# First feed-forward block: one more gate unit moved into the opening schedule, with its PSUM bank, preloaded weights and bank rotation

A Trainium2 kernel in Tile, reviewed for correctness before it was run.

## The reference

~~~python
import math
import jax, jax.numpy as jnp
from jax import lax
import numpy as np
D_MODEL = 1024
BATCH = 1
SEQ = 512
DEPTH = 1
HEAD_DIM = 64
BLK = 128
RMS_EPS = 1e-6
NSA_HEADS = 8
NSA_KV_GROUPS = 2
NSA_CMP_LEN = 32
NSA_CMP_STRIDE = 16
NSA_CMP_HIDDEN = 256
NSA_SLC_LEN = 64
NSA_N_SEL = 16
NSA_WINDOW = 512
DIL_CONFIGS = ((128, 1), (512, 4), (2048, 16))
DIL_HEADS_PER_GROUP = 4
DIL_HEADS = DIL_HEADS_PER_GROUP * len(DIL_CONFIGS)
D_FF = ((8 * D_MODEL // 3 + 127) // 128) * 128
Q_NSA = NSA_HEADS * HEAD_DIM
KV_NSA = NSA_KV_GROUPS * HEAD_DIM
GATE_NSA = NSA_HEADS * 3
QKV_DIL = DIL_HEADS * HEAD_DIM
IN_DIM = Q_NSA + 6 * KV_NSA + GATE_NSA + 3 * QKV_DIL + 2 * D_MODEL
DIL_OUT = DIL_HEADS_PER_GROUP * HEAD_DIM
kernel_name = "hybrid_nsa_dilated_macaron_block"
def rms_norm(x, g):
    xf = x.astype(jnp.float32)
    y = xf * lax.rsqrt(jnp.mean(xf * xf, axis=-1, keepdims=True) + RMS_EPS)
    return (y * g.astype(jnp.float32)).astype(x.dtype)
def swiglu(x, w_gate, w_up, w_down):
    return (jax.nn.silu(x @ w_gate) * (x @ w_up)) @ w_down
def alibi_slopes(n):
    return jnp.asarray(2.0 ** (-8.0 * np.arange(1, n + 1) / n), dtype=jnp.float32)
def masked_softmax(s, mask):
    s = jnp.where(mask, s, -jnp.inf)
    m = jnp.max(s, axis=-1, keepdims=True)
    m = jnp.where(jnp.isfinite(m), m, 0.0)
    p = jnp.exp(s - m)
    den = jnp.maximum(jnp.sum(p, axis=-1, keepdims=True), 1e-30)
    return p / den, (m + jnp.log(den))[..., 0]
def banded_attention(q, k, v, n_prev, max_back, step, slopes):
    N, L, H, hd = q.shape
    G = k.shape[2]
    rep = H // G
    nb = L // BLK
    W = (n_prev + 1) * BLK
    qb = q.reshape(N, nb, BLK, G, rep, hd)
    def windows(t):
        tp = jnp.pad(t, ((0, 0), (n_prev * BLK, 0), (0, 0), (0, 0))).reshape(N, nb + n_prev, BLK, G, hd)
        return jnp.concatenate([tp[:, j:j + nb] for j in range(n_prev + 1)], axis=2)
    kw, vw = windows(k), windows(v)
    s = jnp.einsum('nbqgrd,nbkgd->nbgrqk', qb, kw, preferred_element_type=jnp.float32) * hd ** -0.5
    diff = (jnp.arange(BLK)[:, None] + n_prev * BLK) - jnp.arange(W)[None, :]
    key_abs = jnp.arange(nb)[:, None] * BLK - n_prev * BLK + jnp.arange(W)[None, :]
    s = s - slopes.reshape(G, rep)[:, :, None, None] * (diff * step).astype(jnp.float32)
    mask = ((diff >= 0) & (diff <= max_back))[None, None, None, None] & (key_abs >= 0)[None, :, None, None, None, :]
    p, lse = masked_softmax(s, mask)
    o = jnp.einsum('nbgrqk,nbkgd->nbqgrd', p.astype(v.dtype), vw).reshape(N, L, H, hd)
    lse = lse.transpose(0, 1, 4, 2, 3).reshape(N, L, H)
    return o, lse
def nsa_attention(q, k_cmp, v_cmp, k_slc, v_slc, k_win, v_win, gates,
                  pe_k, w_ck1, w_ck2, pe_v, w_cv1, w_cv2):
    B, S, H, hd = q.shape
    G = NSA_KV_GROUPS
    rep = H // G
    scale = hd ** -0.5
    slopes = alibi_slopes(H)
    sl_gr = slopes.reshape(G, rep)
    pos = jnp.arange(S)
    qg = q.reshape(B, S, G, rep, hd)
    n_cmp = (S - NSA_CMP_LEN) // NSA_CMP_STRIDE + 1
    blk_idx = jnp.arange(n_cmp)[:, None] * NSA_CMP_STRIDE + jnp.arange(NSA_CMP_LEN)[None, :]
    def compress(t, pe, w1, w2):
        tb = t[:, blk_idx] + pe[None, None, :, None, :]
        tb = tb.transpose(0, 1, 3, 2, 4).reshape(B, n_cmp, G, NSA_CMP_LEN * hd)
        return jax.nn.gelu(tb @ w1) @ w2
    kc = compress(k_cmp, pe_k, w_ck1, w_ck2)
    vc = compress(v_cmp, pe_v, w_cv1, w_cv2)
    cmp_end = jnp.arange(n_cmp) * NSA_CMP_STRIDE + NSA_CMP_LEN - 1
    dist_c = pos[:, None] - cmp_end[None, :]
    s_c = jnp.einsum('bsgrd,bcgd->bgrsc', qg, kc, preferred_element_type=jnp.float32) * scale
    s_c = s_c - sl_gr[:, :, None, None] * dist_c.astype(jnp.float32)
    p_cmp, _ = masked_softmax(s_c, dist_c >= 0)
    o_cmp = jnp.einsum('bgrsc,bcgd->bsgrd', p_cmp.astype(vc.dtype), vc).reshape(B, S, H, hd)
    n_slc = S // NSA_SLC_LEN
    c_start = jnp.arange(n_cmp) * NSA_CMP_STRIDE
    s_start = jnp.arange(n_slc) * NSA_SLC_LEN
    overlap = jnp.clip(jnp.minimum(c_start[:, None] + NSA_CMP_LEN, s_start[None, :] + NSA_SLC_LEN)
                       - jnp.maximum(c_start[:, None], s_start[None, :]), 0, None).astype(jnp.float32) / NSA_CMP_LEN
    imp = jnp.einsum('bgrsc,cj->bsgj', p_cmp, overlap)
    jb = jnp.arange(n_slc)[None, :]
    own = (pos // NSA_SLC_LEN)[:, None]
    forced = (jb == 0) | (jb == own) | (jb == own - 1)
    valid = jb * NSA_SLC_LEN <= pos[:, None]
    imp = jnp.where(forced[None, :, None, :], jnp.inf, jnp.where(valid[None, :, None, :], imp, -jnp.inf))
    n_sel = min(NSA_N_SEL, n_slc)
    _, sel = lax.top_k(imp, n_sel)
    kb = k_slc.reshape(B, n_slc, NSA_SLC_LEN, G, hd).transpose(0, 3, 1, 2, 4)
    vb = v_slc.reshape(B, n_slc, NSA_SLC_LEN, G, hd).transpose(0, 3, 1, 2, 4)
    nqb = S // BLK
    bi = jnp.arange(B)[:, None, None, None]
    gi = jnp.arange(G)[None, :, None, None]
    n_keys = n_sel * NSA_SLC_LEN
    def slc_block(args):
        qblk, selblk, qpos = args
        idx = selblk.transpose(0, 2, 1, 3)
        kg = kb[bi, gi, idx].reshape(B, G, BLK, n_keys, hd)
        vg = vb[bi, gi, idx].reshape(B, G, BLK, n_keys, hd)
        kpos = (idx[..., None] * NSA_SLC_LEN + jnp.arange(NSA_SLC_LEN)).reshape(B, G, BLK, n_keys)
        dist = qpos[None, None, :, None] - kpos
        s = jnp.einsum('bqgrd,bgqkd->bgrqk', qblk, kg, preferred_element_type=jnp.float32) * scale
        s = s - sl_gr[None, :, :, None, None] * dist[:, :, None].astype(jnp.float32)
        p, _ = masked_softmax(s, (dist >= 0)[:, :, None])
        return jnp.einsum('bgrqk,bgqkd->bqgrd', p.astype(vg.dtype), vg)
    xs = (qg.reshape(B, nqb, BLK, G, rep, hd).swapaxes(0, 1),
          sel.reshape(B, nqb, BLK, G, n_sel).swapaxes(0, 1),
          pos.reshape(nqb, BLK))
    o_slc = lax.map(slc_block, xs).swapaxes(0, 1).reshape(B, S, H, hd)
    o_win, _ = banded_attention(q, k_win, v_win, NSA_WINDOW // BLK, NSA_WINDOW - 1, 1, slopes)
    g = jax.nn.sigmoid(gates)
    return g[..., 0:1] * o_cmp + g[..., 1:2] * o_slc + g[..., 2:3] * o_win
def dilated_attention(q, k, v):
    B, S, _, hd = q.shape
    hpg = DIL_HEADS_PER_GROUP
    slopes = alibi_slopes(DIL_HEADS).reshape(len(DIL_CONFIGS), hpg)
    outs, lses = [], []
    for gidx, (window, dil) in enumerate(DIL_CONFIGS):
        Lp = -(-S // (dil * BLK)) * dil * BLK
        Ls = Lp // dil
        def strided(t):
            t = jnp.pad(t[:, :, gidx * hpg:(gidx + 1) * hpg], ((0, 0), (0, Lp - S), (0, 0), (0, 0)))
            return t.reshape(B, Ls, dil, hpg, hd).transpose(0, 2, 1, 3, 4).reshape(B * dil, Ls, hpg, hd)
        o, lse = banded_attention(strided(q), strided(k), strided(v), 1, window // dil, dil, slopes[gidx])
        outs.append(o.reshape(B, dil, Ls, hpg, hd).transpose(0, 2, 1, 3, 4).reshape(B, Lp, hpg, hd)[:, :S])
        lses.append(lse.reshape(B, dil, Ls, hpg).transpose(0, 2, 1, 3).reshape(B, Lp, hpg)[:, :S])
    w = jax.nn.softmax(jnp.stack(lses), axis=0)
    o = jnp.sum(w[..., None] * jnp.stack(outs).astype(jnp.float32), axis=0)
    return o.astype(q.dtype)
def token_mixer(h, w_in, pe_k, w_ck1, w_ck2, pe_v, w_cv1, w_cv2, w_nsa_o, w_dil_o, w_mix_out):
    B, S, _ = h.shape
    proj = h @ w_in
    sizes = [Q_NSA, 6 * KV_NSA, GATE_NSA, 3 * QKV_DIL, 2 * D_MODEL]
    q_n, kv_n, g_n, qkv_d, merge = jnp.split(proj, np.cumsum(sizes)[:-1].tolist(), axis=-1)
    q_n = q_n.reshape(B, S, NSA_HEADS, HEAD_DIM)
    kv_n = kv_n.reshape(B, S, 6, NSA_KV_GROUPS, HEAD_DIM)
    g_n = g_n.reshape(B, S, NSA_HEADS, 3)
    o_nsa = nsa_attention(q_n, kv_n[:, :, 0], kv_n[:, :, 1], kv_n[:, :, 2], kv_n[:, :, 3],
                          kv_n[:, :, 4], kv_n[:, :, 5], g_n, pe_k, w_ck1, w_ck2, pe_v, w_cv1, w_cv2)
    qkv_d = qkv_d.reshape(B, S, 3, DIL_HEADS, HEAD_DIM)
    o_dil = dilated_attention(qkv_d[:, :, 0], qkv_d[:, :, 1], qkv_d[:, :, 2])
    y_nsa = o_nsa.reshape(B, S, Q_NSA) @ w_nsa_o
    y_dil = o_dil.reshape(B, S, DIL_OUT) @ w_dil_o
    g_a, g_b = jnp.split(merge, 2, axis=-1)
    y = jax.nn.sigmoid(g_a) * y_nsa + jax.nn.sigmoid(g_b) * y_dil
    return y @ w_mix_out
def setup_inputs(seed: int = 0) -> dict:
    key = jax.random.key(seed)
    ks = iter(jax.random.split(key, 32))
    def w(shape, fan_in):
        return jax.random.normal(next(ks), (DEPTH,) + shape, jnp.float32) * fan_in ** -0.5
    def gain():
        return 1.0 + 0.01 * jax.random.normal(next(ks), (DEPTH, D_MODEL), jnp.float32)
    inp = {}
    inp["x"] = jax.random.normal(next(ks), (BATCH, SEQ, D_MODEL), jnp.float32)
    inp["ffn1_pre"] = gain()
    inp["ffn1_post"] = gain()
    inp["ffn1_w_gate"] = w((D_MODEL, D_FF), D_MODEL)
    inp["ffn1_w_up"] = w((D_MODEL, D_FF), D_MODEL)
    inp["ffn1_w_down"] = w((D_FF, D_MODEL), D_FF)
    inp["mix_pre"] = gain()
    inp["mix_post"] = gain()
    inp["w_in"] = w((D_MODEL, IN_DIM), D_MODEL)
    inp["nsa_pe_k"] = 0.1 * jax.random.normal(next(ks), (DEPTH, NSA_CMP_LEN, HEAD_DIM), jnp.float32)
    inp["nsa_w_ck1"] = w((NSA_CMP_LEN * HEAD_DIM, NSA_CMP_HIDDEN), NSA_CMP_LEN * HEAD_DIM)
    inp["nsa_w_ck2"] = w((NSA_CMP_HIDDEN, HEAD_DIM), NSA_CMP_HIDDEN)
    inp["nsa_pe_v"] = 0.1 * jax.random.normal(next(ks), (DEPTH, NSA_CMP_LEN, HEAD_DIM), jnp.float32)
    inp["nsa_w_cv1"] = w((NSA_CMP_LEN * HEAD_DIM, NSA_CMP_HIDDEN), NSA_CMP_LEN * HEAD_DIM)
    inp["nsa_w_cv2"] = w((NSA_CMP_HIDDEN, HEAD_DIM), NSA_CMP_HIDDEN)
    inp["w_nsa_o"] = w((Q_NSA, D_MODEL), Q_NSA)
    inp["w_dil_o"] = w((DIL_OUT, D_MODEL), DIL_OUT)
    inp["w_mix_out"] = w((D_MODEL, D_MODEL), D_MODEL)
    inp["ffn2_pre"] = gain()
    inp["ffn2_post"] = gain()
    inp["ffn2_w_gate"] = w((D_MODEL, D_FF), D_MODEL)
    inp["ffn2_w_up"] = w((D_MODEL, D_FF), D_MODEL)
    inp["ffn2_w_down"] = w((D_FF, D_MODEL), D_FF)
    return inp
def reference(x, ffn1_pre, ffn1_post, ffn1_w_gate, ffn1_w_up, ffn1_w_down,
              mix_pre, mix_post, w_in, nsa_pe_k, nsa_w_ck1, nsa_w_ck2,
              nsa_pe_v, nsa_w_cv1, nsa_w_cv2, w_nsa_o, w_dil_o, w_mix_out,
              ffn2_pre, ffn2_post, ffn2_w_gate, ffn2_w_up, ffn2_w_down):
    for l in range(DEPTH):
        h = rms_norm(x, ffn1_pre[l])
        x = x + 0.5 * rms_norm(swiglu(h, ffn1_w_gate[l], ffn1_w_up[l], ffn1_w_down[l]), ffn1_post[l])
        h = rms_norm(x, mix_pre[l])
        y = token_mixer(h, w_in[l], nsa_pe_k[l], nsa_w_ck1[l], nsa_w_ck2[l], nsa_pe_v[l],
                        nsa_w_cv1[l], nsa_w_cv2[l], w_nsa_o[l], w_dil_o[l], w_mix_out[l])
        x = x + rms_norm(y, mix_post[l])
        h = rms_norm(x, ffn2_pre[l])
        x = x + 0.5 * rms_norm(swiglu(h, ffn2_w_gate[l], ffn2_w_up[l], ffn2_w_down[l]), ffn2_post[l])
    return x
_drawn_inputs = setup_inputs
def setup_inputs(seed=0):
    import zlib
    import numpy as np
    out = dict(_drawn_inputs(seed))
    spreads = {}
    factors = {'ffn1_pre': 6.258,
     'ffn1_post': 8.0,
     'mix_pre': 5.249,
     'mix_post': 47.695,
     'nsa_pe_k': 8.0,
     'ffn2_pre': 64.0,
     'ffn2_post': 64.0,
     'nsa_pe_v': 8.0}
    for name, (base, spread) in spreads.items():
        noise = np.random.default_rng([zlib.crc32(name.encode()), seed]).standard_normal(out[name].shape)
        drawn = base * np.exp(spread * noise) if base else spread * noise
        out[name] = __import__('jax').numpy.asarray(drawn.astype(out[name].dtype))
    for name, factor in factors.items():
        out[name] = (out[name] * factor).astype(out[name].dtype)
    return out
~~~

## The kernel before

This version passed the check below.

Parts that the change does not touch are left out, as marked.

~~~python
from contextlib import ExitStack
import concourse.bass as bass
import concourse.tile as tile
from concourse import mybir
from concourse.masks import make_identity
F32 = mybir.dt.float32
F32R = mybir.dt.float32r
BF16 = mybir.dt.bfloat16
I32 = mybir.dt.int32
AF = mybir.ActivationFunctionType
OP = mybir.AluOpType
AX = mybir.AxisListType
PSUM = bass.MemoryType.PSUM
P = 128
D = 1024
S = 512
KT = D // P
NT = S // P
DFF = 2816
NF = DFF // P
MIX_TAIL = 8
BUSY = 12
OPEN, SCALED = 2, 6
GATES_AHEAD = 4
LAG = 2
EPS = 1e-6
NCMP = 31
FILL = 1e36
FLOOR = 1e32
C_Q, C_KC, C_VC, C_KS, C_VS, C_KW, C_VW, C_G = 0, 512, 640, 768, 896, 1024, 1152, 1280
C_QD, C_KD, C_VD, C_GA = 1304, 2072, 2840, 3608
SLOTS = dict(x=8, Q=4, KA=4, KB=4, V=4, CP=4, W=2, SP=11, PT=8, of=2, ring=3, CB=1)
ACT_TAGS = dict(E=["Q"] * 4 + ["KA"] * 4 + ["KB"] * 4 + ["x"] * 8 + ["of"] * 2, X=["SP"] * 11,
                O=["PT"] * 8 + ["W"] * 2 + ["CB"], Y=["CP"] * 4 + ["V"] * 2)
SPLIT_TAGS = dict(X=["Q"] * 4 + ["KA"] * 2, O=["V"] * 2 + ["KA"] * 2 + ["KB"] * 4 + ["SP"] * 11 + ["PT"] * 3,
                  Y=["PT"] * 5 + ["W"] * 2 + ["CB"] + ["Q"] * 4)
HOLD_TAGS = ["W"] * 2 + ["Q"] * 4 + ["KA"] * 2 + ["V"] * 2 + ["CB", "ring"]
PS_BUFS = dict(S=3, T=2, V=1, F=2)
PS_TAGS = [t for t in PS_BUFS for _ in range(PS_BUFS[t])]
AFTER_FFN, AFTER_MIX = ("SS", "FF", "SS", "TT"), ("SS", "TT", "FF", "SV")
class Layer:
    def __init__(self, ctx, tc, a):
        self.tc, self.nc, self.a = tc, tc.nc, a
        self.pool = ctx.enter_context(tc.tile_pool(name="sb", bufs=1))
        self.psum = ctx.enter_context(tc.tile_pool(name="ps", bufs=1, space=PSUM))
        self.nps = 0
        self.consts()
    def slot(self, tag, dt=F32, shape=(P, S)):
        return self.pool.tile(list(shape), dt, name=tag + "_s", tag=tag, bufs=SLOTS[tag])
    def sbt(self, tag, shape, dt=F32, bufs=1):
        return self.pool.tile(list(shape), dt, name=tag + "_t", tag=tag, bufs=bufs)
    def bank(self, tag=None):
        if tag is None:
            tag = PS_TAGS[self.nps % 8]
            self.nps += 1
        return self.psum.tile([P, S], F32, name="pb_" + tag, tag="p" + tag, bufs=PS_BUFS[tag])
    def consts(self):
# ... lines 58 to 62 left out
    def raw(self, src, shape):
        r = self.pool.tile([P] + list(shape), F32, name="raw", tag="raw", bufs=3)
        self.nc.sync.dma_start(r, src)
        return r
    def wpair(self, shape):
# ... lines 68 to 71 left out
        for tag in ("whi", "wlo"):
            w = self.pool.tile([P, 1024], F32R, name=tag, tag=tag, bufs=3)[:, :n]
# ... lines 74 to 80 left out
    def wslots(self, src, tag):
# ... lines 82 to 87 left out
        return out
    def ktiles(self, w):
        return [[v[:, k] for k in range(KT)] for v in w]
    def wsplit(self, src, shape):
        hi, lo = self.wpair(shape)
        self.split(hi, lo, src)
        return hi, lo
    def mm3(self, out, lhi, llo, rhi, rlo, start, stop, skip=False):
        mm = self.nc.tensor.matmul
        mm(out, lhi, rhi, start=start, stop=False, skip_group_check=skip)
# ... lines 98 to 105 left out
    def rstd(self, parts, f=1.0):
# ... lines 107 to 109 left out
        if len(parts) == 2:
            nc.vector.tensor_scalar(v, parts[0], parts[1], eps, op0=OP.add, op1=OP.add)
        else:
            nc.vector.tensor_scalar(v, parts[0], eps, None, op0=OP.add)
        r = self.sbt("rs2", [P, 1], bufs=4)
        nc.gpsimd.tensor_tensor(out=r, in0=v, in1=self.mhalf, op=OP.pow)
        return r
    def gains(self, vecs):
        out = []
        for v in vecs:
            gs = [self.slot("CP") for _ in range(2)] if v is not None else None
            for h in range(2 if gs else 0):
                self.nc.sync.dma_start(gs[h], v[h * S:(h + 1) * S].partition_broadcast(P))
            out.append(gs)
# ... lines 124 to 136 left out
    def new_xT(self):
        self.xht = self.sbt("xh", [P, KT, S], F32R)
        self.xlt = self.sbt("xl", [P, KT, S], F32R)
        self.xh = [self.xht[:, k] for k in range(KT)]
        self.xl = [self.xlt[:, k] for k in range(KT)]
    def squares(self, t):
        return [self.meansq(x, S) for x in self.x[2 * t:2 * t + 2]]
    def norm_steps(self, t, pre, tags):
        nc = self.nc
        xn = self.sbt("tmp", [P, D], bufs=2)
        c = slice(t * P, (t + 1) * P)
        xh, xl = self.xht, self.xlt
        pt = {}
        def scale(h, r):
# ... lines 151 to 156 left out
        def cast(h):
            self.last_cast = nc.scalar.copy(xh[:, 4 * h:4 * h + 4, c], pt[h].rearrange("p (j c) -> p j c", j=4)).ins
        def rest(h):
            ks = slice(4 * h, 4 * h + 4)
            nc.vector.tensor_sub(xl[:, ks, c], pt[h].rearrange("p (j c) -> p j c", j=4), xh[:, ks, c].bitcast(F32))
        return scale, transpose, cast, rest
    def norm_T(self, t, pre, tags, sq=None):
# ... lines 164 to 173 left out
    def down(self, acts, wload, nk, tail, tags, post, finish):
        nc = self.nc
        gain = None
        self.pending = []
        ms0, y0 = [], []
        for d in range(2):
            banks = [self.bank(tag) for tag in ("STFV", "STFS")[d]]
            held = []
            def mm(t, k, w):
                c = slice(t * P, (t + 1) * P)
                hi, lo = acts[k]
                self.mm3(banks[t], hi[:, c], lo[:, c], w[0], w[1], k == 0, k == nk - 1)
            for k0 in range(0, nk, 2):
                src = wload(d, k0)
                if d == 1 and k0 >= nk - tail:
                    for j in range(2):
                        w = [self.slot(tags.pop(0), F32R) for _ in range(2)]
                        self.split(w[0], w[1], src[:, j])
                        held.append((k0 + j, w))
                else:
                    hi, lo = self.wsplit(src, [2, S])
                    for j in range(2):
                        for t in range(NT):
                            mm(t, k0 + j, (hi[:, j], lo[:, j]))
            if d == 0:
                gain = post()
                for t in range(NT):
                    ms0.append(self.meansq(banks[t], S))
                    nc.vector.tensor_mul(banks[t], banks[t], gain[0][0])
                    y0.append(banks[t])
                continue
            for t in range(NT):
                for k, w in held:
                    mm(t, k, w)
                if t in (1, 2) and self.pending:
                    self.pending.pop(0)()
                r = self.rstd([ms0[t], self.meansq(banks[t], S)])
                y1 = self.slot("ring")
                nc.vector.tensor_mul(y1, banks[t], gain[0][1])
                for x, y in ((self.x[2 * t], y0[t]), (self.x[2 * t + 1], y1)):
                    nc.vector.scalar_tensor_tensor(x, y, r, x, op0=OP.mult, op1=OP.add)
                finish(t, gain[1])
    def ffn(self, wg, wu, wd, post, finish, xsrc, aside=None, opened=None):
        nc = self.nc
        raws = {}
        first = {}
        def unit(n, f, slots=False):
            w = {"g": wg, "u": wu}[n]
            if opened and f == OPEN and n in opened["raws"]:
                raws[n] = opened["raws"].pop(n)
            elif f % 2 == 0:
                raws[n] = self.raw(w[:, f * P:(f + 2) * P].rearrange("(k p) f -> p k f", p=P), [KT, 2 * P])
            src = raws[n][:, :, (f % 2) * P:(f % 2 + 1) * P]
            if slots:
                return self.wslots(src, "SP")
            return self.ktiles(self.wsplit(src, [KT, P]))
        def mms(w, b, lo, hi):
            c = slice(lo, hi)
            for k in range(KT):
                self.mm3(b[:, c], w[0][k], w[1][k], self.xh[k][:, c], self.xl[k][:, c], k == 0, k == KT - 1)
        def weight_sums(p):
            r = self.raw(wd[2 * p * P:(2 * p + 2) * P].rearrange("(e p) d -> p e d", p=P), [2, D])
            b11, b12, b21, b22 = r[:, 0, 0:S], r[:, 0, S:D], r[:, 1, 0:S], r[:, 1, S:D]
            t3 = self.sbt("tmp", [P, D], bufs=2)[:, 0:S]
            nc.vector.tensor_sub(t3, b22, b12)
            nc.vector.tensor_sub(b12, b12, b11)
            nc.vector.tensor_sub(b22, b22, b12)
            nc.vector.tensor_sub(b21, b21, b22)
            nc.sync.dma_start(self.tdram[p][:, 3], t3)
            nc.sync.dma_start(self.tdram[p][:, 0:3], r.rearrange("p e d -> p (e d)")[:, S:4 * S])
        todo = [(n, f) for f in range(NF) for n in "gu"]
        if opened:
            first = opened["first"]
            self.xh, self.xl = opened["x"]
        for tag, (n, f) in zip("" if opened else "TTFS", todo):
            w = unit(n, f, len(first) == 3)
            b = self.bank(tag)
            first[n, f] = w, b
            mms(w, b, 0, 2 * P)
            if len(first) in (2, 3) and self.pending:
                self.pending.pop(0)()
        self.nps = 7
        tags = {n: list(v) for n, v in ACT_TAGS.items()}
        E, O, X, Y = [], [], [], []
        for f in range(NF):
            p, odd = divmod(f, 2)
            if f == 8 and aside:
                aside()
            if opened and f == SCALED:
                self.xh, self.xl = opened["scaled"]
            bs = []
            for n in "gu":
                if (n, f) in first:
                    w, b = first[n, f]
                    if not opened:
                        mms(w, b, 2 * P, S)
                else:
                    w = unit(n, f)
                    b = self.bank()
                    mms(w, b, 0, S)
                    if opened and f < SCALED:
                        opened["step"]()
                bs.append(b)
            act = self.slot(tags["O"].pop(0)) if odd else self.slot("ring")
            if opened and f < SCALED:
                nc.vector.tensor_mul(act, bs[0], opened["row"])
                nc.scalar.activation(act, act, AF.Silu)
                nc.vector.tensor_mul(bs[1], bs[1], opened["row"])
            else:
                nc.scalar.activation(act, bs[0], AF.Silu)
            nc.vector.tensor_mul(act, act, bs[1])
            if not odd:
                ev = act
                weight_sums(p)
                continue
            O.append(act)
            x = self.slot(tags["X"].pop(0))
            if p % 2 == 0:
                y = self.slot(tags["Y"].pop(0))
                Y.append(y)
            h = slice(0, 256), slice(256, 512)
            nc.vector.tensor_add(x[:, h[0]], ev[:, h[1]], act[:, h[1]])
            nc.vector.tensor_sub(x[:, h[1]], ev[:, h[0]], ev[:, h[1]])
            nc.vector.tensor_sub(ev[:, h[1]], x[:, h[0]], ev[:, h[0]])
            nc.vector.tensor_sub(y[:, h[p % 2]], act[:, h[0]], ev[:, h[1]])
            X.append(x)
            hi, lo = [self.slot(tags["E"].pop(0), F32R) for _ in range(2)]
            self.split(hi, lo, ev)
            E.append((hi, lo))
        self.ffn_down(E, O, X, Y, wd, post, finish, xsrc)
    def ffn_down(self, E, O, X, Y, wd, post, finish, xsrc):
        nc = self.nc
        NP = NF // 2
# ... lines 307 to 310 left out
        for i, nm in enumerate(("T1", "T4", "T2", "T3")):
            weights[nm] = lambda a, n, i=i: self.tdram[a:a + n, :, i].rearrange("a p d -> p a d")
        xh = self.sbt("xh", [P, KT, S], F32R)
        xl = self.sbt("xl", [P, KT, S], F32R)
        parts = {"X": [], "O": [], "Y": []}
        def split_next(nm):
            src = {"X": X, "O": O, "Y": Y}[nm]
            i = len(parts[nm])
            if i == len(src):
                return
            if nm == "X" and i < KT:
                hi, lo = xh[:, i], xl[:, i]
            else:
                hi, lo = [self.slot(tags[nm].pop(0), F32R) for _ in range(2)]
            c = slice(0, 256) if nm == "Y" and i == len(src) - 1 else slice(0, S)
            self.split(hi[:, c], lo[:, c], src[i][:, c])
            parts[nm].append((hi, lo))
        def product(a, wname, banks, start, stop, side=None, tail=0, keep=None, between=None):
            held = []
            def mm(t, k, w):
                hi, lo = a(k, t)
                self.mm3(banks[t], hi, lo, w[0], w[1], start and k == 0, stop and k == NP - 1, True)
            for k0 in range(0, NP, 4):
                n = min(4, NP - k0)
                r = self.raw(weights[wname](k0, n), [n, S])
                for k1 in range(0, n, 2):
                    m = min(2, n - k1)
                    if keep and k0 + k1 + m > NP - tail:
                        for j in range(m):
                            w = [self.slot(keep.pop(0), F32R) for _ in range(2)]
                            self.split(w[0], w[1], r[:, k1 + j])
                            held.append((k0 + k1 + j, w))
                        continue
                    hi, lo = self.wsplit(r[:, k1:k1 + m], [m, S])
                    for j in range(m):
                        k = k0 + k1 + j
                        if k >= NP - tail:
                            held.append((k, (hi[:, j], lo[:, j])))
                        else:
                            for t in range(2):
                                mm(t, k, (hi[:, j], lo[:, j]))
                        if side:
                            side(k)
            for t in range(2):
                for k, w in held:
                    mm(t, k, w)
                if t == 0 and between:
                    between()
        def half(lst, off):
# ... lines 360 to 363 left out
        a = [self.bank("F") for _ in range(2)]
        product(half(E, 0), "B11", a, True, False, lambda k: k % 2 == 0 and split_next("X"))
        u2 = [self.slot("ring") for _ in range(2)]
        for t in range(2):
# ... lines 368 to 372 left out
        c = [self.bank("T") for _ in range(2)]
        product(half(parts["X"], 256), "T3", c, True, False, lambda k: k % 2 == 0 and split_next("O"))
        c22 = [self.slot("of") for _ in range(2)]
        for t in range(2):
# ... lines 377 to 407 left out
        def between():
            scaled(2, 0, c[0])
            while self.pending:
                self.pending.pop(0)()
        product(half(parts["O"], 256), "T4", c, False, True, None, 6, list(HOLD_TAGS), between)
        update(2, (c[0], c22[0]))
# ... lines 414 to 418 left out
    def wcols(self, segs):
        w = self.a["w_in"][0]
        n = sum(s[1] for s in segs)
        r = self.pool.tile([P, KT, n], F32, name="raw", tag="raw", bufs=3)
# ... lines 423 to 427 left out
    def proj_T(self, src, bank=None, part=None, w=None):
        if w is None:
            w = [[v[:, k] for k in range(KT)] for v in self.wsplit(src, [KT, P])]
        if bank is None:
            bank = self.bank("F")
        c = slice(*(part or (0, S)))
        for k in range(KT):
            self.mm3(bank[:, c], w[0][k], w[1][k], self.xh[k][:, c], self.xl[k][:, c], k == 0, k == KT - 1)
        return bank, w
    def k_parts(self, b, perm):
# ... lines 438 to 512 left out
    def w_cmp(self, which):
        return self.a["nsa_w_ck1" if which == 0 else "nsa_w_cv1"][0].rearrange("(j p) n -> p j n", p=P)
    def hidden_early(self, which):
        r = self.raw(self.w_cmp(which)[:, 0:8], [8, 256])
# ... lines 517 to 522 left out
    def hidden(self, which, gs, early):
# ... lines 524 to 528 left out
        for u in range(4):
            if u < 2:
                w = early[4 * u:4 * u + 4]
            else:
                hi, lo = self.wsplit(r[:, 4 * u - 8:4 * u - 4], [4, 256])
                w = [(hi[:, i], lo[:, i]) for i in range(4)]
            for i in range(4):
# ... lines 536 to 549 left out
    def compressed(self, u1):
# ... lines 551 to 572 left out
        for k in range(2):
            self.mm3(o, wh[:, k], wl[:, k], hh[:, k], hl[:, k], k == 0, k == 1)
        self.kcs = self.sbt("kcs", [P, 2, 2, 32], F32R)
        self.split(self.kcs[:, :, 0], self.kcs[:, :, 1], o.rearrange("p (g b) -> p g b", g=2))
        o = ob[0:64, 64:128]
        for k in range(2):
            self.mm3(o, hh[:, 2 + k], hl[:, 2 + k], wh[:, 2 + k, 0:64], wl[:, 2 + k, 0:64], k == 0, k == 1)
        self.vcs = [self.sbt(f"vcs{half}", [P, 2 * 64], F32R) for half in range(2)]
        for half, v in enumerate(self.vcs):
# ... lines 582 to 586 left out
    def v_weights(self, n=280):
# ... lines 588 to 590 left out
        for k0, nk in ((0, 3), (3, 3), (6, 2)):
            r = self.pool.tile([P, nk, n], F32, name="raw", tag="raw", bufs=3)
            o = 0
            for c, m in ((C_VS, P), (C_VW, P), (C_G, 24)):
                nc.sync.dma_start(r[:, :, o:o + m], w[:, k0:k0 + nk, c:c + m])
                o += m
            ws.append(self.wsplit(r, [nk, n]))
        return ws
    def v_nsa(self, ws, n=280):
# ... lines 600 to 602 left out
        for t in range(NT):
            b = self.bank("FFTT"[t])
            for k in range(KT):
                w = ws[k // 3]
                c = slice(t * P, (t + 1) * P)
                self.mm3(b[:, 0:n], self.xh[k][:, c], self.xl[k][:, c], w[0][:, k % 3], w[1][:, k % 3], k == 0, k == KT - 1)
            v = self.slot("V", F32R).rearrange("p (n h d) -> p n h d", n=4, h=2)
            src = b[:, 0:256].rearrange("p (n d) -> p n d", n=4)
# ... lines 611 to 652 left out
    PLACE = {3: (0, 0), 2: (1, 0), 0: (1, 384), 1: (2, 0)}
    TPLACE = {0: (0, 0), 1: (1, 0), 3: (1, 384), 2: (2, 0)}
# ... lines 655 to 708 left out
    def nsa(self, fillers):
# ... lines 710 to 736 left out
        for n in range(len(heads) + LAG):
# ... lines 738 to 744 left out
            if m >= 0:
                i, half, br = heads[m]
                probs[m] = self.hb_probs(*live.pop(m), self.gate[:, :, (i + 4 * half) * 3 + 1 + br])
            if n < len(heads):
                i, half, br = heads[n]
# ... lines 750 to 755 left out
            if m >= 0:
                i, half, br = heads[m]
                if br == 0:
                    out = self.bank("V")
                    if half == 0:
                        of = self.slot("of")
                self.hb_values(probs.pop(m), br, half, out, br == 0)
                if br == 1:
                    nc.tensor.matmul(out, self.vcs[half], cmps[i], start=False, stop=True, skip_group_check=True)
# ... lines 765 to 770 left out
            if n < 2:
                self.hidden(n, gs[n], early)
                if n == 0:
                    early = self.hidden_early(1)
                else:
                    hid = self.gelu()
            if n == 2:
# ... lines 778 to 787 left out
    def dil(self, fillers):
# ... lines 789 to 800 left out
        nc.vector.tensor_add(base2, base2, self.dm[:, 384:512])
        stats, probs, raws, bias = [], [], {}, {}
        def project(g, j):
            if j == 0:
                bias[g] = []
                for n in range(2 if g == 0 else 1):
                    w = self.slot("W")
                    width = 256 if g == 0 else P
                    for m in range(S // width):
                        sl = -slopes[4 * g + 2 * n + m] * (1, 4, 4)[g]
# ... lines 811 to 814 left out
                probs.append([])
                raws["q"] = self.wcols([(C_QD + 256 * g, 256)])
                raws["k"] = self.wcols([(C_KD + 256 * g, 256)])
            b, _ = self.proj_T(raws["q"][:, :, j * P:(j + 1) * P])
            q = self.q_parts(b, perms[g])
            b, _ = self.proj_T(raws["k"][:, :, j * P:(j + 1) * P])
            return (q,) + self.k_parts(b, perms[g])
        def attend(g, j, q, kb, ka):
            st = stats[g]
            for half in range(2):
# ... lines 825 to 827 left out
                if g == 0:
                    for ts in ((1, 2), (3, 0)):
# ... lines 830 to 838 left out
                        for t, ncol, o in blocks:
                            self.softmax_rows(pt[:, o], b[:, o], w[:, 256 - ncol:256], st[:, t, hh, 0:1], st[:, t, hh, 1:2])
                            rows[t] = pt[:, o]
                else:
                    pt = self.slot("SP" if (g == 1 and hh < 3) else ("CB" if (g, hh) == (2, 3) else "CP"))
                    b = self.bank("S")
                    for t in range(NT):
# ... lines 846 to 851 left out
                probs[g].append(rows)
            if j == 1 and g:
                nc.sync.dma_start(self.sdram[g - 1].rearrange("(n r) c -> n r c", r=4), st.rearrange("p t h s -> p t (h s)"))
        prev = None
        for g in range(3):
            for j in range(2):
                cur = (g, j) + project(g, j)
                if prev is not None:
                    attend(*prev)
                    fillers()
# ... lines 862 to 874 left out
        for g in range(3):
            nc.vector.tensor_sub(fac[g], mn, nat[g][:, :, :, 0])
            self.last_exp = nc.scalar.activation(fac[g], fac[g], AF.Exp).ins
            dst_ = z if g == 0 else zt
            nc.vector.scalar_tensor_tensor(dst_, nat[g][:, :, :, 1], 1e-30, fac[g], op0=OP.max, op1=OP.mult)
            if g:
# ... lines 881 to 883 left out
        for g in range(3):
            nc.vector.tensor_mul(fac[g], fac[g], z)
            if g == 0:
                gf.append(fac[0])
            else:
                nc.sync.dma_start(self.fdram[g - 1].rearrange("(t p) c -> p t c", p=P), fac[g])
                f = self.sbt(f"gf{g}", [P, NT, 4])
# ... lines 891 to 900 left out
        r = self.wcols([(C_VD, 256)])
        ws = [self.wsplit(r[:, 4 * u:4 * u + 4], [4, 256]) for u in range(2)]
        vt.append([])
        for t in range(NT):
            b = self.bank("F")
            c = slice(t * P, (t + 1) * P)
            for k in range(KT):
                w = ws[k // 4]
                self.mm3(b[:, 0:256], self.xh[k][:, c], self.xl[k][:, c], w[0][:, k % 4], w[1][:, k % 4], k == 0, k == KT - 1)
            vt[0].append(keep(b[:, 0:256], 0, t))
        fillers()
        banks = [self.bank(tag) for tag in "SSTT"]
        wv = self.a["w_in"][0][:, C_VD + 256:C_VD + 768]
        for k0 in range(0, KT, 2):
            if k0 % 4 == 0:
                r = self.raw(wv[k0 * P:(k0 + 4) * P].rearrange("(k p) f -> p k f", p=P), [4, S])
            w = self.wsplit(r[:, k0 % 4:k0 % 4 + 2], [2, S])
            for j in range(2):
                xs = [x[k0 + j].rearrange("p (n r) -> p r n", r=4) for x in (self.xh, self.xl)]
                for t in range(NT):
                    self.mm3(banks[t], xs[0][:, t], xs[1][:, t], w[0][:, j], w[1][:, j], k0 + j == 0, k0 + j == KT - 1)
        for g in (1, 2):
            vt.append([keep(banks[t][:, 256 * g - 256:256 * g], g, t) for t in range(NT)])
            fillers()
        def value(g, t, hh):
            return vt[g][t][:, hh].rearrange("p h d -> p (h d)")
        def transposed(g, hh):
# ... lines 928 to 940 left out
            for kbs in ((0, 2), (1, 3)):
                b = self.bank("T")
                o, places = 0, []
                for kk in kbs:
                    qts = [t for t in (kk, kk + 1) if t < NT]
                    for n, t in enumerate(qts):
                        blk = pr[t][:, P:2 * P] if t == kk and t > 0 else pr[t][:, 0:P]
                        nc.tensor.transpose(b[:, o + n * P:o + (n + 1) * P], blk, self.ident)
                    places.append((kk, slice(kk * P, (kk + len(qts)) * P), slice(o, o + len(qts) * P)))
# ... lines 950 to 975 left out
        for n in range(len(items) + 1):
# ... lines 977 to 982 left out
            if g == 0:
                acc = self.slot("ring")
            values(g, hh, pend.pop(n - 1), acc)
            if g < 2:
                continue
# ... lines 988 to 992 left out
            if half == 1:
                hi, lo = [self.slot("W" if j == 0 else "CP", F32R) for _ in range(2)]
                self.split(hi, lo, of)
                self.dh.append(hi)
                self.dl.append(lo)
    def mixer(self, post, finish):
# ... lines 999 to 1004 left out
        def fill(n):
            def f():
                for _ in range(n):
                    u = next(units, None)
                    if u is not None:
                        self.merge_unit(u)
            return f
# ... lines 1012 to 1024 left out
        def load_gates(d):
            if d < KT:
                gates.append([self.slot("KB" if d < 2 else "SP") for _ in range(2)])
                for g, u in zip(gates[d], (d, 8 + d)):
                    nc.sync.dma_start(g, self.gdram[u])
        for d in range(GATES_AHEAD):
            load_gates(d)
        for d in range(KT):
            if d % 2 == 0:
                r = self.pool.tile([P, 4, 256], F32, name="raw", tag="raw", bufs=3)
                for h in range(2):
                    nc.sync.dma_start(r[64 * h:64 * h + 64], wn[h][:, :, d * P:(d + 2) * P])
                w = self.wsplit(r, [4, 256])
                if d % 4 == 0:
                    rd = self.raw(wd[:, :, d * P:(d + 4) * P], [2, 512])
                    w_d = self.wsplit(rd, [2, 512])
            b1, b2 = self.bank(), self.bank()
            c = slice((d % 2) * P, (d % 2 + 1) * P)
            for k in range(4):
                self.mm3(b1, w[0][:, k, c], w[1][:, k, c], self.oh[k], self.ol[k], k == 0, k == 3)
            c = slice((d % 4) * P, (d % 4 + 1) * P)
            for k in range(2):
                self.mm3(b2, w_d[0][:, k, c], w_d[1][:, k, c], self.dh[k], self.dl[k], k == 0, k == 1)
            load_gates(d + GATES_AHEAD)
            g1, g2 = gates[d]
# ... lines 1050 to 1054 left out
            hi, lo = self.slot(ytags[2 * d], F32R), self.slot(ytags[2 * d + 1], F32R)
            self.split(hi, lo, g1)
            ys.append((hi, lo))
        wm = a["w_mix_out"][0]
        raw = {}
        def wload(d, k0):
            if k0 % 4 == 0:
                raw["r"] = self.raw(wm[k0 * P:(k0 + 4) * P, d * S:(d + 1) * S].rearrange("(a p) d -> p a d", p=P), [4, S])
            return raw["r"][:, k0 % 4:k0 % 4 + 2]
        self.load_x(self.xdram)
        self.down(ys, wload, KT, MIX_TAIL, ["SP"] * 11 + ["CB"] + ["KB"] * 4, post, finish)
    def load_x(self, src):
        self.x = []
        for t in range(NT):
            for h in range(2):
                x = self.slot("x")
                self.nc.sync.dma_start(x, src[t * P:(t + 1) * P, h * S:(h + 1) * S])
                self.x.append(x)
    def opening(self, wg, wu):
        nc, a = self.nc, self.a
        ET = mybir.EngineType
        xt = [self.slot("x") for _ in range(KT)]
        raw = [self.pool.tile([P, 4, S], F32, name="raw", tag="raw", bufs=3) for _ in range(2)]
        gcol = self.sbt("gcol", [P, KT])
        xh = [self.slot("SP", F32R) for _ in range(KT)]
        xl = [self.slot(t, F32R) for t in ["KA"] * 4 + ["KB"] * 4]
        def lw(eng, k, n):
            eng.dma_start(raw[k // 4][:, k % 4:k % 4 + n], a["w0"][k * P:(k + n) * P].rearrange("(n p) f -> p n f", p=P))
        nc.scalar.dma_start(gcol, a["g0"])
        lw(nc.scalar, 0, 1)
        for k in range(KT):
            nc.sync.dma_start(xt[k], a["xt"][k * P:(k + 1) * P])
            if k in (0, 1, 3, 5):
                lw(nc.sync, k + 1, 2 if k else 1)
        xn = []
        for t in range(2):
            xn.append(self.sbt("tmp", [P, D], bufs=2))
            nc.sync.dma_start(xn[t], a["x"][0][t * P:(t + 1) * P])
        raws = {"g": self.raw(wg[:, OPEN * P:(OPEN + 2) * P].rearrange("(k p) f -> p k f", p=P), [KT, 2 * P])}
        for t in range(2, NT):
            xn.append(self.sbt("tmp", [P, D], bufs=2))
            nc.sync.dma_start(xn[t], a["x"][0][t * P:(t + 1) * P])
        raws["u"] = self.raw(wu[:, OPEN * P:(OPEN + 2) * P].rearrange("(k p) f -> p k f", p=P), [KT, 2 * P])
        ones = self.sbt("onesq", [P, P])
        nc.gpsimd.memset(ones, 1.0)
        banks = [self.bank(t) for t in "TTFS"]
        rowb = self.bank("V")
        ss = self.sbt("ssum", [P, NT])
        rs = self.sbt("srt", [P, NT])
        with self.tc.manual_schedule(engines={ET.Activation, ET.DVE, ET.PE}):
            for i in range(BUSY):
                nc.tensor.transpose(rowb[:, (i % 4) * P:(i % 4 + 1) * P], self.ident, self.ident)
            w = None
            for k in range(KT):
                if k % 2 == 0:
                    w = [v.rearrange("p (j f) -> p j f", j=2) for v in self.wpair([2 * S])]
                hi, lo = [v[:, k % 2] for v in w]
                src = raw[k // 4][:, k % 4]
                g = gcol[:, k:k + 1]
                if k == 0:
                    nc.vector.tensor_copy(hi, src)
                nc.scalar.mul(xh[k], xt[k], g)
                if k:
                    nc.scalar.copy(hi, src)
                nc.vector.scalar_tensor_tensor(xl[k], xt[k], g, xh[k].bitcast(F32), op0=OP.mult, op1=OP.subtract)
                nc.vector.tensor_sub(lo, src, hi.bitcast(F32))
                for i, (l, r) in enumerate(((hi, xh[k]), (hi, xl[k]), (lo, xh[k]))):
                    for b in range(4):
                        c = slice((b // 2 + 2 * (b % 2)) * P, (b // 2 + 2 * (b % 2) + 1) * P)
                        nc.tensor.matmul(banks[b], l[:, c], r, start=k == 0 and i == 0, stop=k == KT - 1 and i == 2)
            for t in range(NT):
                nc.scalar.activation(xn[t], xn[t], AF.Square, scale=D ** -0.5, accum_out=ss[:, t:t + 1])
            nc.vector.tensor_scalar(ss, ss, EPS, None, op0=OP.add)
            nc.gpsimd.tensor_tensor(out=rs, in0=ss, in1=self.mhalf.to_broadcast([P, NT]), op=OP.pow)
            diag = self.slot("V")
            for t in range(NT):
                nc.vector.tensor_scalar(diag[:, t * P:(t + 1) * P], self.ident, rs[:, t:t + 1], None, op0=OP.mult)
            nc.tensor.matmul(rowb, ones, diag, start=True, stop=True)
            row = self.slot("V")
            nc.scalar.copy(row, rowb)
        self.new_xT()
        scaled = self.xh, self.xl
        left = list(range(KT))
        def step():
            if left:
                k = left.pop(0)
                nc.vector.scalar_tensor_tensor(xt[k], xt[k], gcol[:, k:k + 1], row, op0=OP.mult, op1=OP.mult)
                self.split(scaled[0][k], scaled[1][k], xt[k])
        todo = [(n, f) for f in range(2) for n in "gu"]
        self.pending = []
        return dict(raws=raws, first={nf: (None, b) for nf, b in zip(todo, banks)}, x=(xh, xl), row=row, step=step,
                    scaled=scaled)
    def run(self, out):
        nc, a = self.nc, self.a
        self.xdram = self.tc.dram_tile([S, D], F32, name="xdram")
        self.x2dram = self.tc.dram_tile([S, D], F32, name="x2dram")
        self.tdram = self.tc.dram_tile([NF // 2, P, 4, S], F32, name="tdram")
        opened = self.opening(a["ffn1_w_gate"][0], a["ffn1_w_up"][0])
        def boundary(post, pre, store, tags=None):
            def load():
                return self.gains((post, pre))
            def finish(t, gain):
                if store is not None:
                    for h in range(2):
                        nc.sync.dma_start(store[t * P:(t + 1) * P, h * S:(h + 1) * S], self.x[2 * t + h])
                if pre is not None:
                    if t == 0:
                        self.new_xT()
                    self.pending.append(self.norm_T(t, gain, tags[t]))
            return load, finish
        self.ffn(a["ffn1_w_gate"][0], a["ffn1_w_up"][0], a["ffn1_w_down"][0],
                 *boundary(a["ffn1_post"][0], a["mix_pre"][0], self.xdram, AFTER_FFN), a["x"][0], self.distances, opened)
        self.mixer(*boundary(a["mix_post"][0], a["ffn2_pre"][0], self.x2dram, AFTER_MIX))
        self.ffn(a["ffn2_w_gate"][0], a["ffn2_w_up"][0], a["ffn2_w_down"][0],
                 *boundary(a["ffn2_post"][0], None, out), self.x2dram)
_INS = ['x', 'ffn1_pre', 'ffn1_post', 'ffn1_w_gate', 'ffn1_w_up', 'ffn1_w_down',
        'mix_pre', 'mix_post', 'w_in', 'nsa_pe_k', 'nsa_w_ck1', 'nsa_w_ck2',
        'nsa_pe_v', 'nsa_w_cv1', 'nsa_w_cv2', 'w_nsa_o', 'w_dil_o', 'w_mix_out',
        'ffn2_pre', 'ffn2_post', 'ffn2_w_gate', 'ffn2_w_up', 'ffn2_w_down', 'xt', 'g0', 'w0']
def build(tc, *aps):
    with ExitStack() as ctx:
        layer = Layer(ctx, tc, dict(zip(_INS, aps)))
        layer.run(aps[len(_INS)][0])
def kernel(**inputs):
    import numpy as np
    import concourse.bacc as bacc
    from concourse.bass_utils import run_bass_kernel_spmd
    nc = bacc.Bacc("TRN2", target_bir_lowering=False, num_devices=1)
    arrays, args = {}, []
    inputs = dict(inputs)
    inputs["xt"] = np.asarray(inputs["x"])[0].T
    inputs["g0"] = np.asarray(inputs["ffn1_pre"])[0].reshape(KT, P).T
    inputs["w0"] = np.concatenate([np.asarray(inputs[n])[0][:, 0:2 * P] for n in ("ffn1_w_gate", "ffn1_w_up")], axis=1)
    for name in _INS:
        a = np.ascontiguousarray(inputs[name])
        arrays[f"in_{name}_dram"] = a
        args.append(nc.dram_tensor(f"in_{name}_dram", a.shape, mybir.dt.from_np(a.dtype), kind="ExternalInput").ap())
    args.append(nc.dram_tensor("out_0_dram", (1, S, D), F32, kind="ExternalOutput").ap())
# ... lines 1193 to 1197 left out
~~~

## The change

The opening already computes the first four gate and up products on activations that carry the pre-norm gain but not yet the row scale. This version adds a fifth product there, the gate unit of `f == 2`, so that the tensor engine works while the row sums of squares and the `pow` are being computed. The product uses the preloaded `raws["g"]` and a second F bank, and it joins `first` so that the main loop skips that unit. The raw-weight lookup and the starting bank of the rotation are adjusted to match.

~~~diff
--- before.py
+++ after.py
@@ -218,11 +218,9 @@
         raws = {}
         first = {}
         def unit(n, f, slots=False):
             w = {"g": wg, "u": wu}[n]
-            if opened and f == OPEN and n in opened["raws"]:
-                raws[n] = opened["raws"].pop(n)
-            elif f % 2 == 0:
+            if f % 2 == 0 and not (opened and f == OPEN):
                 raws[n] = self.raw(w[:, f * P:(f + 2) * P].rearrange("(k p) f -> p k f", p=P), [KT, 2 * P])
             src = raws[n][:, :, (f % 2) * P:(f % 2 + 1) * P]
             if slots:
                 return self.wslots(src, "SP")
@@ -243,17 +241,18 @@
             nc.sync.dma_start(self.tdram[p][:, 0:3], r.rearrange("p e d -> p (e d)")[:, S:4 * S])
         todo = [(n, f) for f in range(NF) for n in "gu"]
         if opened:
             first = opened["first"]
+            raws = opened["raws"]
             self.xh, self.xl = opened["x"]
         for tag, (n, f) in zip("" if opened else "TTFS", todo):
             w = unit(n, f, len(first) == 3)
             b = self.bank(tag)
             first[n, f] = w, b
             mms(w, b, 0, 2 * P)
             if len(first) in (2, 3) and self.pending:
                 self.pending.pop(0)()
-        self.nps = 7
+        self.nps = 0 if opened else 7
         tags = {n: list(v) for n, v in ACT_TAGS.items()}
         E, O, X, Y = [], [], [], []
         for f in range(NF):
             p, odd = divmod(f, 2)
@@ -1096,9 +1095,9 @@
             nc.sync.dma_start(xn[t], a["x"][0][t * P:(t + 1) * P])
         raws["u"] = self.raw(wu[:, OPEN * P:(OPEN + 2) * P].rearrange("(k p) f -> p k f", p=P), [KT, 2 * P])
         ones = self.sbt("onesq", [P, P])
         nc.gpsimd.memset(ones, 1.0)
-        banks = [self.bank(t) for t in "TTFS"]
+        banks = [self.bank(t) for t in "TTFSF"]
         rowb = self.bank("V")
         ss = self.sbt("ssum", [P, NT])
         rs = self.sbt("srt", [P, NT])
         with self.tc.manual_schedule(engines={ET.Activation, ET.DVE, ET.PE}):
@@ -1128,8 +1127,11 @@
             nc.gpsimd.tensor_tensor(out=rs, in0=ss, in1=self.mhalf.to_broadcast([P, NT]), op=OP.pow)
             diag = self.slot("V")
             for t in range(NT):
                 nc.vector.tensor_scalar(diag[:, t * P:(t + 1) * P], self.ident, rs[:, t:t + 1], None, op0=OP.mult)
+            w = self.ktiles(self.wsplit(raws["g"][:, :, 0:P], [KT, P]))
+            for k in range(KT):
+                self.mm3(banks[4], w[0][k], w[1][k], xh[k], xl[k], k == 0, k == KT - 1)
             nc.tensor.matmul(rowb, ones, diag, start=True, stop=True)
             row = self.slot("V")
             nc.scalar.copy(row, rowb)
         self.new_xT()
@@ -1139,9 +1141,9 @@
             if left:
                 k = left.pop(0)
                 nc.vector.scalar_tensor_tensor(xt[k], xt[k], gcol[:, k:k + 1], row, op0=OP.mult, op1=OP.mult)
                 self.split(scaled[0][k], scaled[1][k], xt[k])
-        todo = [(n, f) for f in range(2) for n in "gu"]
+        todo = [(n, f) for f in range(3) for n in "gu"]
         self.pending = []
         return dict(raws=raws, first={nf: (None, b) for nf, b in zip(todo, banks)}, x=(xh, xl), row=row, step=step,
                     scaled=scaled)
     def run(self, out):
~~~

## The check

The check is the build for the chip, then a run in the instruction-level simulator with its race detector on. The run must end, and the outputs must be finite and agree with the reference within bounds. The ways it can end:

A. it passes
B. a data race: two accesses to the same memory (SBUF, PSUM or DRAM) that nothing orders, a PSUM bank conflict among them
C. a semaphore race: a wait that different increments can meet, or an increment or clear that is not ordered with a wait and can change what the wait sees
D. deadlock or hang: instructions wait on each other for ever, whether the build finds the cycle, the simulator stops, or the run times out
E. NaN or inf turns up in an output or on the way
F. wrong values: finite, but they differ from the reference by more than the check allows
G. a read of memory that was never written or still holds another tile's data, or an access out of bounds
H. the build refuses the kernel: no space, an operand or instruction that the hardware rules do not allow, or a check of the builder such as low-precision accumulation
I. the chip stops the program with an error

## The review, before the run

**Bank rotation, safe.** `PS_TAGS` is S S S T T V F F. The opening holds T, T, F, S, F and V (`rowb`). Previously `nps = 7` gave (g,2) an F and (u,2) an S. Now (g,2) has the F from `"TTFSF"` and `nps = 0` gives (u,2) an S. Units of f=3 get S, S; f=4 gets T, T; f=5 gets V, F, exactly as before. The third S waits for (u,1), which f=1 consumes. No tag exceeds `PS_BUFS`.

**Fifth product, safe.** `self.mm3(banks[4], w[0][k], w[1][k], xh[k], xl[k], ...)` has the operands that `mms(w, b, 0, S)` used, with start at k=0 and stop at k=7. `opened["x"]` is this same unscaled pair. Since f=2 is below `SCALED`, the result is still multiplied by `opened["row"]`. The zip of six `todo` entries with five banks stops at (g,2).

**Raw weights, safe.** Rebinding `raws = opened["raws"]` in `ffn` is seen by the closure `unit`. (u,2) reads the preloaded first half, f=3 reads the second halves, and f=4 reloads. The order of `raw` tiles is unchanged, with three slots.

**Slots in the manual block, probably safe.** `wsplit` takes a fifth whi/wlo pair out of three slots. It waits for the k=2,3 matmuls, which come earlier in PE order. The `raws["g"]` load precedes `xn[2]` on the sync queue, so the squares and the new split form no cycle. The body of `split` is not shown, so its engine choice inside `manual_schedule` is a small unknown.

**Second feed-forward block, safe.** With `opened` None, `unit` loads on even f and `nps` stays 7.

**Count of `step` calls, least trusted.** The scaled activations are produced one k tile per call of `step`: `k = left.pop(0)`, then `self.split(scaled[0][k], scaled[1][k], xt[k])`. `left` starts with KT = 8 entries. The only call is `if opened and f < SCALED: opened["step"]()`, in the `else` branch taken when `(n, f)` is not in `first`.

Before the change, that branch ran for g and u at f = 2, 3, 4, 5, which is 8 calls for 8 tiles. Now (g,2) is in `first` and takes the other branch, which does nothing when `opened` is set. The calls are u at f=2 plus two each at f=3, 4, 5, so 1 + 6 = 7. Tiles 0 to 6 are written and `left` still holds 7. Nothing drains it: at `f == SCALED` the code only runs `self.xh, self.xl = opened["scaled"]`, and from there `f < SCALED` is false.

Unit (g,6) then runs `mms` over `range(KT)`, and at k=7 it reads `self.xh[7]` and `self.xl[7]`. Those are `xht[:, 7]` and `xlt[:, 7]` from `new_xT`, the first tiles of tags `xh` and `xl` in the code shown, each with one buffer. No instruction shown has written those 512 columns. The tiles have slots because their other seven columns were written, so slot allocation alone need not object.

The read is of never-written SBUF, which the simulator fills with NaN. Every gate and up product from f=6 to f=21 accumulates it. If it is not reported at the read, it appears as NaN in the outputs. No missing semaphore is involved, because there is no producer to wait for.

A repair would call `step` for (g,2) as well, or drain `left` before switching to `opened["scaled"]`.

Chances: A 3%, B 1%, C 1%, D 2%, E 33%, F 3%, G 55%, H 2%, I 0%.

Forecast: G

## The result

The version read memory that it had not written, or went out of bounds.

~~~text
RuntimeError: Attempt to read data for sbuf tensor xh_t_329 (id: 56) accessed memory that's uninitialized
~~~

## The repair

A later version passed the same check. Against the failing version:

~~~diff
--- before.py
+++ after.py
@@ -1116,36 +1116,36 @@
                 if k:
                     nc.scalar.copy(hi, src)
                 nc.vector.scalar_tensor_tensor(xl[k], xt[k], g, xh[k].bitcast(F32), op0=OP.mult, op1=OP.subtract)
                 nc.vector.tensor_sub(lo, src, hi.bitcast(F32))
                 for i, (l, r) in enumerate(((hi, xh[k]), (hi, xl[k]), (lo, xh[k]))):
                     for b in range(4):
                         c = slice((b // 2 + 2 * (b % 2)) * P, (b // 2 + 2 * (b % 2) + 1) * P)
                         nc.tensor.matmul(banks[b], l[:, c], r, start=k == 0 and i == 0, stop=k == KT - 1 and i == 2)
             for t in range(NT):
+                if t == 2:
+                    w = self.ktiles(self.wsplit(raws["g"][:, :, 0:P], [KT, P]))
                 nc.scalar.activation(xn[t], xn[t], AF.Square, scale=D ** -0.5, accum_out=ss[:, t:t + 1])
             nc.vector.tensor_scalar(ss, ss, EPS, None, op0=OP.add)
             nc.gpsimd.tensor_tensor(out=rs, in0=ss, in1=self.mhalf.to_broadcast([P, NT]), op=OP.pow)
             diag = self.slot("V")
             for t in range(NT):
                 nc.vector.tensor_scalar(diag[:, t * P:(t + 1) * P], self.ident, rs[:, t:t + 1], None, op0=OP.mult)
-            w = self.ktiles(self.wsplit(raws["g"][:, :, 0:P], [KT, P]))
             for k in range(KT):
                 self.mm3(banks[4], w[0][k], w[1][k], xh[k], xl[k], k == 0, k == KT - 1)
             nc.tensor.matmul(rowb, ones, diag, start=True, stop=True)
             row = self.slot("V")
             nc.scalar.copy(row, rowb)
         self.new_xT()
         scaled = self.xh, self.xl
         left = list(range(KT))
         def step():
-            if left:
-                k = left.pop(0)
+            for k in [left.pop(0) for _ in range(min(1 + (len(left) == KT), len(left)))]:
                 nc.vector.scalar_tensor_tensor(xt[k], xt[k], gcol[:, k:k + 1], row, op0=OP.mult, op1=OP.mult)
                 self.split(scaled[0][k], scaled[1][k], xt[k])
         todo = [(n, f) for f in range(3) for n in "gu"]
         self.pending = []
         return dict(raws=raws, first={nf: (None, b) for nf, b in zip(todo, banks)}, x=(xh, xl), row=row, step=step,
                     scaled=scaled)
     def run(self, out):
         nc, a = self.nc, self.a
         self.xdram = self.tc.dram_tile([S, D], F32, name="xdram")
~~~

## Which parts matter

Each of these was run through the same check:

- only the part of the repair at lines 1125 to 1125 (from `nc.scalar.activation(xn[t], xn[t], AF.Square, scale=D ** -0.5, accum_o`) of the failing version: read memory that it had not written, or went out of bounds, as before
- only the part of the repair at lines 1131 to 1131 (from `w = self.ktiles(self.wsplit(raws["g"][:, :, 0:P], [KT, P]))`) of the failing version: was refused by the build ("AssertionError: matmul contraction dimension (K) mismatch: lhsT has 2, rhs has 128 /   line 1178, in build: layer.run(aps[len(_INS)][0]) /   line 1153, in run: opened = self.opening(a["ffn1_w_gate"][0], a["ffn1_w_up"][0])")
- only the part of the repair at lines 1141 to 1142 (from `if left:`) of the failing version: passed the check

## Why

**The fault.** The scaled activations are written one k tile per call of `step`. The list starts as `left = list(range(KT))`, which is 8 entries. Each call runs `k = left.pop(0)` and then `self.split(scaled[0][k], scaled[1][k], xt[k])`. The only call shown is `opened["step"]()`, guarded by `if opened and f < SCALED:`. It sits in the branch taken when `(n, f)` is not in `first`.

**The count.** With `SCALED` = 6 and `first` holding the gate and up units of f = 0 and 1, that branch ran for two units at each of f = 2, 3, 4, 5. That is 8 calls for 8 tiles.

The change widened the list to `todo = [(n, f) for f in range(3) for n in "gu"]` and gave it five banks, so (g,2) entered `first`. That unit now takes the other branch, where `if not opened:` is false and neither a product nor `step` runs. The calls become 1 at f = 2 and 2 each at f = 3, 4, 5, which is 7. Column tile 7 of both new tiles is never written.

**How the message arises.** At f = 6 the code runs `self.xh, self.xl = opened["scaled"]`. The (g,6) unit goes through `mms`, whose loop `for k in range(KT)` reaches k = 7. It passes `self.xh[k]`, which is `self.xht[:, 7]`, as a matmul operand. The first matmul of `mm3` reads the hi operand, so `xh` is reached before `xl`.

The tool names `xh_t_329`. Tiles made by `self.sbt("xh", ...)` are named `xh_t`, whereas the opening's own unscaled hi tiles come from `self.slot("SP", F32R)` and are named `SP_s`. The tile is therefore not the unscaled operand of the new fifth product.

**The repair.** The line that cures it is `for k in [left.pop(0) for _ in range(min(1 + (len(left) == KT), len(left)))]:`. It replaces `if left:` and `k = left.pop(0)`. The first call finds 8 entries and takes two, and the other six calls take one each, so 2 + 6 = 8. Every column is written before the switch at f = 6. This supplies the missing writes and does not merely silence the check. Applied alone, it passed.

**What has nothing to do with it.** The other two edits move `w = self.ktiles(self.wsplit(raws["g"][:, :, 0:P], [KT, P]))` from after the `diag` loop to `t == 2` of the squares loop.

- Adding the early copy alone failed as before.
- Deleting the late copy alone was refused. `w` was then still the pair of views from the k loop, so `w[0][k]` indexed partitions, and the build reported "lhsT has 2, rhs has 128".

The pair only places that split earlier among the squares. The run with the `step` edit alone kept the late placement and passed.

**Not settled.** The message gives no instruction or column, and `ffn_down` also makes a tile named `xh_t`, so the opening's tile and k = 7 at (g,6) come from the count and not from the tool. Whether the moved split gains any time is not shown by any run above.

## On a chip

It would do harm on a chip: every gate and up product of the first block from f = 6 to f = 21 would take its last eighth of the contraction from whatever bytes lay in column tile 7 of the two activation tiles, giving wrong or non-finite outputs, and nothing in the code shown would stop it. This rests on the code; no page or run shown says what those SBUF bytes would hold.

## The review in hindsight

The review was right. The deciding step was to count the calls of `step` against the length of `left`: "The calls are u at f=2 plus two each at f=3, 4, 5, so 1 + 6 = 7." It then followed the missing tile 7 to its reader at f = 6 and noted that nothing drains `left`.

It also separated this from slot allocation: the tiles hold slots because their other columns were written, so slot allocation alone need not object.

It hedged between a refused read and a NaN in the outputs, 55% against 33%, and chose the refused read, which is what the simulator reported. Its note that the split inside the manual block was "probably safe" held: the run with only the `step` edit kept that split in its place and passed. Of the two fixes it suggested, neither is exactly the one applied; both are not run.

## What to carry to other kernels

When a unit of work is moved out of a loop, look for side work that rode on that loop's branch, here one `step` call per unit, and recount the calls against the items they must process. A helper guarded by `if left:` tolerates too many calls but says nothing when there are too few. At the point where the consumer switches to the new buffers, check that every column has been written.
